# A change to a kernel

A Trainium2 kernel in raw Bass. Each change is traced through the code before it is run; then its result is given, and at the end why.

## The inputs

From the reference program:

~~~python
D_MODEL = 1024
BATCH = 1
SEQ = 1024
DEPTH = 1
DEC_BATCH = 8
DEC_SEQ = 1
PAST_LEN = 4096
PAGE_SIZE = 128
MLA_HEADS = 8
Q_LORA = 384
KV_LORA = 256
QK_NOPE = 64
QK_ROPE = 32
V_HEAD = 64
Q_BLOCK = 128
RET_HEADS = 4
RET_DK = 128
RET_DV = 256
RET_CHUNK = 128
PEER_HEADS = 8
N_KEYS = 128
N_EXPERTS = N_KEYS * N_KEYS
PEER_DQ = 256
PEER_TOPK = 16
PEER_BLOCK = 128
ROPE_BASE = 10000.0
EPS = 1e-6
IN_WIDTH = Q_LORA + KV_LORA + QK_ROPE + 2 * RET_HEADS * RET_DK + 2 * RET_HEADS * RET_DV + 2 * D_MODEL
kernel_name = 'hybrid_mla_retention_peer_step'
_drawn_inputs = setup_inputs
def setup_inputs(seed: int = 0) -> dict:
    key = jax.random.key(seed)
    ks = jax.random.split(key, 24)
    f32 = jnp.float32
    n_pages = PAST_LEN // PAGE_SIZE
    n_phys = (DEC_BATCH * n_pages * 5) // 4
    def nrm(k, shape, scale):
        return jax.random.normal(k, shape, f32) * scale
    def gain(k, shape):
        return 1.0 + 0.02 * jax.random.normal(k, shape, f32)
    page_table = jax.random.permutation(ks[5], n_phys)[: DEC_BATCH * n_pages].reshape(DEC_BATCH, n_pages).astype(jnp.int32)
    return {
        'x_prompt': nrm(ks[0], (BATCH, SEQ, D_MODEL), 1.0),
        'x_sample': nrm(ks[1], (DEC_BATCH, DEC_SEQ, D_MODEL), 1.0),
        'cache_ckv': nrm(ks[2], (DEPTH, n_phys, PAGE_SIZE, KV_LORA), 1.0),
        'cache_krope': nrm(ks[3], (DEPTH, n_phys, PAGE_SIZE, QK_ROPE), 1.0),
        'state_ret': nrm(ks[4], (DEPTH, DEC_BATCH, RET_HEADS, RET_DK, RET_DV), RET_DK ** -0.5),
        'page_table': page_table,
        'attn_norm_g': gain(ks[6], (DEPTH, D_MODEL)),
        'w_in': nrm(ks[7], (DEPTH, D_MODEL, IN_WIDTH), D_MODEL ** -0.5),
        'q_norm_g': gain(ks[8], (DEPTH, Q_LORA)),
        'w_uq': nrm(ks[9], (DEPTH, Q_LORA, MLA_HEADS * (QK_NOPE + QK_ROPE)), Q_LORA ** -0.5),
        'kv_norm_g': gain(ks[10], (DEPTH, KV_LORA)),
        'w_uk': nrm(ks[11], (DEPTH, KV_LORA, MLA_HEADS, QK_NOPE), KV_LORA ** -0.5),
        'w_uv': nrm(ks[12], (DEPTH, KV_LORA, MLA_HEADS, V_HEAD), KV_LORA ** -0.5),
        'ret_norm_g': gain(ks[13], (DEPTH, RET_HEADS * RET_DV)),
        'w_oa': nrm(ks[14], (DEPTH, MLA_HEADS * V_HEAD, D_MODEL), (MLA_HEADS * V_HEAD) ** -0.5),
        'w_ob': nrm(ks[15], (DEPTH, RET_HEADS * RET_DV, D_MODEL), (RET_HEADS * RET_DV) ** -0.5),
        'w_out': nrm(ks[16], (DEPTH, D_MODEL, D_MODEL), D_MODEL ** -0.5),
        'ffn_norm_g': gain(ks[17], (DEPTH, D_MODEL)),
        'peer_w_q': nrm(ks[18], (DEPTH, D_MODEL, PEER_HEADS * PEER_DQ), D_MODEL ** -0.5),
        'peer_sub_keys': nrm(ks[19], (DEPTH, 2, PEER_HEADS, N_KEYS, PEER_DQ // 2), (PEER_DQ // 2) ** -0.5),
        'peer_u': nrm(ks[20], (DEPTH, N_EXPERTS, D_MODEL), D_MODEL ** -0.5),
        'peer_v': nrm(ks[21], (DEPTH, N_EXPERTS, D_MODEL), PEER_HEADS ** -0.5),
        'final_norm_g': gain(ks[22], (D_MODEL,)),
    }
def setup_inputs(seed=0):
    import zlib
    import numpy as np
    out = dict(_drawn_inputs(seed))
    spreads = {}
    factors = {'cache_krope': 2.79,
     'q_norm_g': 8.0,
     'kv_norm_g': 2.738,
     'ret_norm_g': 10.425,
     'final_norm_g': 7.679,
     'ffn_norm_g': 4.343}
    for name, (base, spread) in spreads.items():
        noise = np.random.default_rng([zlib.crc32(name.encode()), seed]).standard_normal(out[name].shape)
        drawn = base * np.exp(spread * noise) if base else spread * noise
        out[name] = __import__('jax').numpy.asarray(drawn.astype(out[name].dtype))
    for name, factor in factors.items():
        out[name] = (out[name] * factor).astype(out[name].dtype)
    return out
~~~

## The kernel

This version passes the check below. Parts that the changes do not touch are left out, as marked.

~~~python
from contextlib import ExitStack
import numpy as np
import concourse.bass as bass
from concourse import mybir
ALU = mybir.AluOpType
ACT = mybir.ActivationFunctionType
F32 = mybir.dt.float32
I32 = mybir.dt.int32
U32 = mybir.dt.uint32
AX = mybir.AxisListType.X
ds = bass.ds
P = 128
EPS = 1e-6
ROPE_BASE = 10000.0
TOPK = 16
NEG = -1e30
GELU_C = float(np.sqrt(2.0 / np.pi))
GELU_A = 0.044715
RSQRT_MAGIC = 1597463007.0
class Signal:
    def __init__(self, sem, per):
        self.sem, self.per = sem, per
    def wait(self, eng, t, k=None):
        value = t * self.per + (self.per if k is None else k)
        if isinstance(value, int) and value <= 0:
            return
        eng.wait_ge(self.sem, value)
class Link:
    def __init__(self, sem):
        self.sem, self.k = sem, 0
    def __call__(self, eng, ins):
        ins.then_inc(self.sem, 1)
        self.k += 1
        eng.wait_ge(self.sem, self.k)
    def mark(self, ins):
        ins.then_inc(self.sem, 1)
        self.k += 1
    def join(self, eng):
        eng.wait_ge(self.sem, self.k)
class Jobs:
    def __init__(self, filled, drained, order, banks, blocks, before=None):
        self.filled, self.drained, self.banks, self.before, self.blocks = filled, drained, banks, before, blocks
        self.at, self.fills, self.total, fills = {}, {}, 0, 0
        for t, name, n in order:
            self.at[t, name], self.fills[t, name] = self.total, fills
            self.total += n
            fills += 0 if name in blocks else n
    def bank(self, t, name, i=0):
        return self.banks[(self.at[t, name] + i) % len(self.banks)]
    def may_fill(self, pe, t, name, i=0):
        j = self.at[t, name] + i
        if self.before is not None and j < len(self.banks):
            pe.wait_ge(self.before.drained, self.before.total)
        if j >= len(self.banks):
            pe.wait_ge(self.drained, j + 1 - len(self.banks))
    def wait_filled(self, eng, t, name, i=0):
        assert name not in self.blocks
        eng.wait_ge(self.filled, self.fills[t, name] + i + 1)
    def wait_drained(self, eng, t, name, i=0):
        if t >= 0:
            eng.wait_ge(self.drained, self.at[t, name] + i + 1)
def program(nc, a, out, const):
    _, SEQ, D = a["x_prompt"].shape
    NB = a["x_sample"].shape[0]
    _, NPHYS, PAGE, KVL = a["cache_ckv"].shape
    ROPE = a["cache_krope"].shape[3]
    _, _, RH, RDK, RDV = a["state_ret"].shape
    NPAGES = a["page_table"].shape[1]
    QL = a["q_norm_g"].shape[1]
    NH = a["w_uk"].shape[2]
    NOPE = a["w_uk"].shape[3]
    VH = a["w_uv"].shape[3]
    _, _, PH, NK, PD = a["peer_sub_keys"].shape
    assert PAGE == P and NK == P and PD == P and RDK == P and D == 1024 and NB == 8
    HD = NOPE + ROPE
    T = SEQ // P
    KC = D // P
    QC = QL // P
    SCALE = float(HD) ** -0.5
    O_CKV, O_KR = QL, QL + KVL
    O_RQ = O_KR + ROPE
    O_RV = O_RQ + 2 * RH * RDK
    O_RG = O_RV + RH * RDV
    O_GA = O_RG + RH * RDV
    RING = 8
    w_in, w_uq, w_oa, w_ob, w_out, w_q = (a[n][0] for n in ("w_in", "w_uq", "w_oa", "w_ob", "w_out", "peer_w_q"))
    BW = 512
    stream = [("linA", w_in, c, min(BW, O_RG - c)) for c in range(0, O_RG, BW)]
    NA = len(stream)
    stream += [("uq", w_uq, c, min(BW, NH * HD - c)) for c in range(0, NH * HD, BW)]
    NU = len(stream) - NA
# ... lines 92 to 97 left out
    WSLOTS = 4
    KPS = 2
# ... lines 100 to 109 left out
    def used_through(t, name, i):
        return sum(load_at[t, name, i])
    with ExitStack() as ctx:
        def sb(name, words, dt=F32):
            return ctx.enter_context(nc.sbuf_tensor(name, [P, words], dt))
        def sem(name):
            return ctx.enter_context(nc.semaphore(name))
        def signal(name, per=1):
            return Signal(sem(name), per)
        def grid(ap, n):
            return ap.rearrange("p (a b) -> p a b", a=n)
# ... lines 121 to 138 left out
        KV = sb("KV", max(NH * SEQ, NPAGES * KVL) + max(T * NH * VH, NPAGES * ROPE + 3072))
        VAT = max(NH * SEQ, NPAGES * KVL)
# ... lines 141 to 155 left out
        WK = sb("WK", max(4 * D, NPAGES * P) + 8)
# ... lines 157 to 189 left out
        def cut(words):
            cuts.append(cuts[-1] + words)
            assert cuts[-1] <= NH * P
            return qt[:, cuts[-2]:cuts[-1]]
# ... lines 194 to 211 left out
        PS = ctx.enter_context(nc.psum_tensor("PS", [P, 8 * 512], F32))
# ... lines 213 to 222 left out
        def prob_groups(t):
            return -(-(t + 1) // 4)
# ... lines 225 to 232 left out
        A = Jobs(sem("act_filled"), sem("act_drained"), a_order, bank[0:3], blocks)
        DJ = Jobs(sem("dve_filled"), sem("dve_drained"),
                 [(t, n, c) for t in range(T) for n, c in (("retA", 1), ("stateU", 1), ("score", NH), ("out", 2), ("pscore", 2))],
                 [PS[:, 4 * 512:6 * 512]], blocks)
        KJ = Jobs(sem("keys_filled"), sem("keys_drained"), [(0, "keys", 4)], bank[0:4], blocks)
# ... lines 238 to 240 left out
        AS = Jobs(sem("s_act_filled"), sem("s_act_drained"), [(0, n, c) for n, c in s_names], bank[0:2], blocks, A)
        DS = Jobs(sem("s_dve_filled"), sem("s_dve_drained"), [(0, "out", 2), (0, "pscore", 2)], [PS[:, 4 * 512:6 * 512]],
# ... lines 243 to 256 left out
        ret_squares = signal("ret_squares")
        ret_rstd = signal("ret_rstd")
        ret_normed = signal("ret_normed", RH)
        ret_gated = signal("ret_gated")
        merged = signal("merged")
        x2_normed = signal("x2_normed")
        q_rstd_in = signal("q_rstd_in")
        top_shifted = signal("top_shifted")
        top_exp = signal("top_exp")
        chosen = signal("chosen")
        committed = signal("committed")
        ckv_stored = sem("ckv_stored")
        fd = Link(sem("front_steps"))
        pdl = Link(sem("expert_steps"))
        gate_pool, gate_dve, gate_pe, gate_sp = (sem(f"{e}_passed") for e in ("pool", "dve", "pe", "sp"))
        row_in = [sem(f"row_arrived{i}") for i in range(RING)]
        u_used = signal("u_used", P)
        v_pe_used = signal("v_pe_used", P // SHARE)
        v_dve_used = signal("v_dve_used", P - P // SHARE)
        NPAIR = PH * TOPK
        STEPS = T * NPAIR + LAG
        turns = []
        for s in range(STEPS):
            turns += [("u", s)] if s < T * NPAIR else []
            turns += [("v", s - LAG)] if s >= LAG else []
        turn_of = {turn: i for i, turn in enumerate(turns)}
        def row_slot(kind, n):
            i = turn_of[kind, n] % RING
            return rows[:, i * D:(i + 1) * D]
        def wait_row(eng, kind, n):
            i = turn_of[kind, n]
            eng.wait_ge(row_in[i % RING], 16 * (i // RING + 1))
        def wait_row_free(eng, i):
            if i < RING:
                return
            kind, n = turns[i - RING]
            if kind == "u":
                eng.wait_ge(u_used.sem, n + 1)
            elif n % SHARE == SHARE - 1:
                eng.wait_ge(v_pe_used.sem, n // SHARE + 1)
            else:
                eng.wait_ge(v_dve_used.sem, n // SHARE + 1)
        gelu_in = signal("gelu_in", PH)
        coefs_ready = signal("coefs_ready", PH)
        diag_ready = signal("diag_ready", P // SHARE)
        gelu_tanh = signal("gelu_tanh", PH)
        sums_read = signal("sums_read", 2)
        y_ready = signal("y_ready")
        y_stored = sem("y_stored")
        state_out = sem("state_out")
        table_in = sem("table_in")
        s_state_in = signal("s_state_in", 16)
        s_state_new = signal("s_state_new")
        s_state_stored = signal("s_state_stored", 16)
        s_masked = signal("s_masked", 2)
        s_outer = signal("s_outer")
        s_oret = signal("s_oret")
        s_oret_added = signal("s_oret_added", 2)
        s_zero = sem("s_zero")
        s_ret_sum = sem("s_ret_sum")
        s_staged = signal("s_staged", 4)
        NCH = NPAGES // 4
# ... lines 319 to 343 left out
        def sp_blocks(sp, t, name):
            for i in range(count[name]):
                n0, k = load_at[t, name, i]
                for n in range(n0, n0 + k):
                    _, _, w, k0, kn, c, wd = loads[n]
                    if n >= WSLOTS:
                        sp.wait_ge(w_used, n + 1 - WSLOTS)
                    at = (n % WSLOTS) * KPS * BW
                    sp.dma_start(wbuf[:, at:at + kn * wd].rearrange("p (k c) -> p k c", k=kn),
                                 w[k0 * P:(k0 + kn) * P, c:c + wd].rearrange("(k p) c -> p k c", p=P)
                                 ).then_inc(w_in_s[n % WSLOTS], 16)
        def sp_rope(sp, t):
            q_roped.wait(sp, t - 1)
            sp.dma_start(ropeb[:, :], const["rope"][ds(t * P, P), :]).then_inc(rope_in.sem, 16)
        def sp_residual(sp, t):
            sp.wait_ge(y_stored, 16 * max(t - 1, 0))
            if t == T:
                sp.dma_start(xr[t % 2][0:NB, :], a["x_sample"].rearrange("b s d -> (b s) d")).then_inc(xr_in.sem, 16)
            else:
                sp.dma_start(xr[t % 2][:, :], a["x_prompt"][0][ds(t * P, P), :]).then_inc(xr_in.sem, 16)
        def sp_front(sp, t, sample=False):
            if not sample:
                committed.wait(sp, t - 1)
                sp.dma_start(maskb[:, 0:(t + 1) * P], const["mask"][:, (T - 1 - t) * P:T * P]).then_inc(mask_in.sem, 16)
# ... lines 368 to 383 left out
            for name in ("oa", "gate", "out", "wq"):
                sp_blocks(sp, t, name)
            if not sample:
                sp_rope(sp, t + 1)
                sp_blocks(sp, t + 1, "linA")
        def sp_store_y(sp, t, n=P):
            y_ready.wait(sp, t)
            dst = (out["y_p"][0][ds(t * P, P), :] if n == P else out["y_s"].rearrange("b s d -> (b s) d"))
            sp.dma_start(dst, xr[t % 2][0:n, :]).then_inc(y_stored, 16)
        def s_state_buf(b):
            return KV[:, VAT + NPAGES * ROPE:VAT + NPAGES * ROPE + RH * RDV]
        def sp_sample(sp):
            pv_done.wait(sp, T - 1)
            def load_state(b):
                sp.dma_start(s_state_buf(b).rearrange("p (h e) -> p h e", h=RH),
                             a["state_ret"][0][ds(b, 1)].rearrange("o h d e -> d (o h) e")).then_inc(s_state_in.sem, 16)
            def load_pages(b, c):
                numbers = [sp.value_load(pages_reg[0:1, ds(b * NPAGES + 4 * c + k, 1)], min_val=0, max_val=NPHYS - 1)
                           for k in range(4)]
                for k, page in enumerate(numbers):
                    p = 4 * c + k
                    sp.dma_start(KV[:, p * KVL:(p + 1) * KVL],
                                 a["cache_ckv"][0][ds(page, 1)].rearrange("o p c -> (o p) c")).then_inc(s_pages[c].sem, 16)
                    sp.dma_start(KV[:, VAT + p * ROPE:VAT + (p + 1) * ROPE],
                                 a["cache_krope"][0][ds(page, 1)].rearrange("o p c -> (o p) c")).then_inc(s_pages[c].sem, 16)
# ... lines 409 to 461 left out
        def pool_gathers(pool):
            for i, (kind, n) in enumerate(turns):
                t, m = divmod(n, NPAIR)
                if kind == "u" and m == 0:
                    chosen.wait(pool, t)
                wait_row_free(pool, i)
                pool.indirect_dma_start(row_slot(kind, n), None, a["peer_u" if kind == "u" else "peer_v"][0],
                                        bass.IndirectOffsetOnAxis(ap=pe_id[t % 2][:, m:m + 1], axis=0)
                                        ).then_inc(row_in[i % RING], 16)
        @block.gpsimd
        def _(pool):
            nc.gpsimd.memset(state[:, :], 0.0).then_inc(zeroed, 1)
            pool.wait_ge(keys_read, 1)
            pool_gathers(pool)
            pool.wait_ge(p_ids, 1)
            for table, places in ((a["peer_u"][0], p_u), (a["peer_v"][0], p_v)):
                for h in range(PH):
                    pool.indirect_dma_start(places[h], None, table, bass.IndirectOffsetOnAxis(ap=p_id[:, h:h + 1], axis=0)
                                            ).then_inc(p_u_in[h] if places is p_u else p_v_in, 16)
        checkpoints = []
        def beside(front, experts, pairs, turns_of_front=FRONT_YIELDS):
            names, done = [], 0
            for i, at_ in enumerate(front):
                upto = min(pairs, (i + 1) * pairs // turns_of_front)
                names.append((at_, upto - done))
                for _ in range(upto - done):
                    next(experts)
                done = upto
            assert len(names) == turns_of_front or pairs == 0, len(names)
            for _ in range(pairs - done):
                next(experts)
            checkpoints.append(names)
        DIAGS = D // P
        def diag(n):
            i = n // SHARE % DIAGS
            return diags[:, i * P:(i + 1) * P]
        def transposes(J, t, pe, name, i, chunks, n=P, m=P):
            J.may_fill(pe, t, name, i)
            b = J.bank(t, name, i)
            for k, src in enumerate(chunks):
                last = nc.tensor.transpose(b[0:m, k * n:(k + 1) * n], src, ident[0:n, 0:n])
            last.then_inc(J.filled, 1)
        def pe_block(pe, J, t, name, i, lhs, bnk=None):
            n0, slots = load_at[t, name, i]
            tj = 0 if t == T else t
            if bnk is None:
                J.may_fill(pe, tj, name, i)
                bnk = J.bank(tj, name, i)[:, 0:loads[n0][6]]
            for n in range(n0, n0 + slots):
                _, _, _, k0, kn, _, wd = loads[n]
                at = (n % WSLOTS) * KPS * BW
                pe.wait_ge(w_in_s[n % WSLOTS], 16 * (n // WSLOTS + 1))
                for j in range(kn):
                    last = nc.tensor.matmul(bnk, lhs[:, (k0 + j) * P:(k0 + j + 1) * P], wbuf[:, at + j * wd:at + (j + 1) * wd],
                                            start=(k0 + j == 0), stop=(n == n0 + slots - 1 and j == kn - 1))
                last.then_inc(w_used, 1)
                if slots == 4 and n == n0 + 1:
                    yield name
            yield name
        def pe_linA(pe, t):
            J, tj = (AS, 0) if t == T else (A, t)
            x_normed.wait(pe, t)
            for i in range(2):
                transposes(J, tj, pe, "xT", i, [xload[:, (4 * i + k) * P:(4 * i + k + 1) * P] for k in range(4)])
            yield "xT"
            J.wait_drained(pe, tj, "xT", 1)
            for i in range(NA):
                yield from pe_block(pe, J, t, "linA", i, xt)
        def pe_front(pe, t, sample=False):
            J, DD = (AS, DS) if sample else (A, DJ)
# ... lines 532 to 536 left out
            transposes(J, tj, pe, "rqT", 0, [rqk[:, h * P:(h + 1) * P] for h in range(RH)])
            if not sample:
                transposes(J, tj, pe, "rkT", 0, [rqk[:, (RH + h) * P:(RH + h + 1) * P] for h in range(RH)])
                J.wait_drained(pe, tj, "ckT")
# ... lines 541 to 595 left out
                def scores(h):
                    DD.may_fill(pe, tj, "score", h)
                    for i in range(0, (t + 1) * P, 512):
                        w = min(512, (t + 1) * P - i)
                        last = nc.tensor.matmul(DD.bank(tj, "score", h)[:, i:i + w], qt[0:HD, h * P:(h + 1) * P],
                                                key_t[0:HD, h, i:i + w], start=True, stop=True)
                    last.then_inc(DD.filled, 1)
# ... lines 603 to 722 left out
        def pe_sample_attention(pe):
            ktb = [KV[:, VAT + NPAGES * ROPE + i * 1536:VAT + NPAGES * ROPE + (i + 1) * 1536] for i in range(2)]
            def attend(b):
                s_staged.wait(pe, b)
                def turn(c):
                    s_pages[c].wait(pe, b)
                    for part in range(3):
                        s_kt_drained.wait(pe, b, 3 * c + part - 2)
                        w = P if part < 2 else ROPE
                        for k in range(4):
                            pg_ = 4 * c + k
                            src = KV[:, pg_ * KVL + part * P:pg_ * KVL + (part + 1) * P] if part < 2 else \
                                KV[:, VAT + pg_ * ROPE:VAT + (pg_ + 1) * ROPE]
                            last = nc.tensor.transpose(bank[part][0:w, k * P:(k + 1) * P], src, ident[:, :])
                        last.then_inc(s_kt_filled.sem, 1)
                def score(c):
                    s_kt_drained.wait(pe, b, 3 * c + 3)
                    s_sc_drained.wait(pe, b, c - 1)
                    if c == 0:
                        s_ot_drained.wait(pe, b, 0)
                    for part in range(3):
                        w = P if part < 2 else ROPE
                        last = nc.tensor.matmul(bank[4 + c % 2][0:NH, :], qs[0:w, part * NH:(part + 1) * NH],
                                                ktb[c % 2][0:w, part * 512:(part + 1) * 512], start=(part == 0), stop=(part == 2))
                    last.then_inc(s_sc_filled.sem, 1)
                turn(0)
                for c in range(NCH):
                    if c + 1 < NCH:
                        turn(c + 1)
                    score(c)
                    yield "page"
# ... lines 754 to 778 left out
                for c in range(2):
                    last = nc.tensor.transpose(bank[4][:, c * NH:(c + 1) * NH], o_lat[0:NH, c * P:(c + 1) * P],
                                               ident[0:NH, 0:NH])
                last.then_inc(s_ot_filled.sem, 1)
            for b in range(NB):
                yield from attend(b)
            s_ot_drained.wait(pe, NB - 1)
            for h in range(NH):
                for c in range(2):
                    last = nc.tensor.matmul(bank[6][0:NB, h * VH:(h + 1) * VH], ota[:, (c * NH + h) * NB:(c * NH + h + 1) * NB],
                                            uv[:, c * 512 + h * VH:c * 512 + (h + 1) * VH], start=(c == 0), stop=(c == 1))
            last.then_inc(s_ov_filled, 1)
        ukt = WK[:, 0:2 * NH * P]
        psq = rt
        def pe_experts(pe):
            for step in range(STEPS):
                n = step - LAG
                if n >= 0 and n % SHARE == SHARE - 1:
                    m = n % NPAIR
                    diag_ready.wait(pe, 0, n // SHARE + 1)
                    wait_row(pe, "v", n)
                    if m == SHARE - 1:
                        sums_read.wait(pe, n // NPAIR - 1)
                    for c in range(2):
                        last = nc.tensor.matmul(bank[3 + 4 * c], diag(n), row_slot("v", n)[:, c * 512:(c + 1) * 512],
                                                start=(m == SHARE - 1), stop=(m == NPAIR - 1))
                    last.then_inc(v_pe_used.sem, 1)
                if step % 2:
                    yield "rows"
        @block.tensor
        def _(pe):
            pe.wait_ge(const_in, 16 * CONST_LOADS)
            pe.wait_ge(setup_in, 16)
            for i in range(4):
                transposes(KJ, 0, pe, "keys", i, [rows[:, (4 * i + k) * P:(4 * i + k + 1) * P] for k in range(4)])
            pe.wait_ge(KJ.drained, 4)
            pe.sem_inc(keys_read, 1)
            for _ in pe_linA(pe, 0):
                pass
            experts = pe_experts(pe)
            beside(pe_front(pe, 0), experts, 0)
            for t in range(1, T):
                beside(pe_front(pe, t), experts, NPAIR // 2)
            beside(pe_front(pe, T, sample=True), experts, (NPAIR + LAG) // 2, SAMPLE_YIELDS)
            committed.wait(pe, T)
            pe.wait_ge(p_built, 2)
# ... lines 825 to 839 left out
        def act_block(act, J, t, tj, name, i, emit):
            if load_at[t, name, i][1] == 4:
                yield name
            act.wait_ge(w_used, used_through(t, name, i))
            emit(J.bank(tj, name, i)).then_inc(J.drained, 1)
            yield name
        def act_drain(act, J, tj, name, i, emit):
            J.wait_filled(act, tj, name, i)
            emit(J.bank(tj, name, i)).then_inc(J.drained, 1)
        copy = nc.scalar.copy
        def act_copy(dst, scale=1.0):
            return lambda b: nc.scalar.activation(dst, b, ACT.Copy, scale=scale)
        def act_gained(act, J, tj, name, i, dst, gain, count=4):
            J.wait_filled(act, tj, name, i)
            b = J.bank(tj, name, i)
            for k in range(count):
                g = count * i + k
                last = nc.scalar.activation(dst[:, g * P:(g + 1) * P], b[:, k * P:(k + 1) * P], ACT.Copy,
                                            scale=gain[:, g:g + 1])
            last.then_inc(J.drained, 1)
        def act_x_load(act, t):
            A.wait_drained(act, t - 1, "wq", 3)
            if t == T:
                act.wait_ge(s_zero, 1)
                act.dma_start(xload[0:NB, :], a["x_sample"].rearrange("b s d -> (b s) d")).then_inc(x_in.sem, 16)
            else:
                act.dma_start(xload, a["x_prompt"][0][ds(t * P, P), :]).then_inc(x_in.sem, 16)
        def act_linA(act, t):
            J, tj = (AS, 0) if t == T else (A, t)
            for i in range(2):
                act_gained(act, J, tj, "xT", i, xt, attn_gain_t)
            yield "xT"
            for i in range(NA):
                wd = stream[i][3]
                yield from act_block(act, J, t, tj, "linA", i,
                                     lambda b: nc.scalar.activation(z[:, i * BW:i * BW + wd], b[:, 0:wd], ACT.Copy))
        def act_front(act, t, sample=False):
            J = AS if sample else A
            tj = 0 if sample else t
            def gained(name, i, dst, gain, count=4):
                act_gained(act, J, tj, name, i, dst, gain, count)
            gained("qlT", 0, t2, q_gain_t, QC)
            act_drain(act, J, tj, "ckT", 0, lambda b: nc.scalar.activation(t2[:, 3 * P:5 * P], b[:, 0:2 * P], ACT.Copy))
            act_drain(act, J, tj, "rqT", 0, lambda b: nc.scalar.activation(rqt, b, ACT.Copy))
            if not sample:
                act_drain(act, J, tj, "rkT", 0, lambda b: nc.scalar.activation(rkt, b, ACT.Copy, scale=float(RDK) ** -0.5))
                act_drain(act, J, tj, "knat", 0, lambda b: nc.scalar.activation(
# ... lines 887 to 981 left out
            for i in range(4):
                act_drain(act, J, tj, "pqT", i, lambda b: nc.scalar.activation(WK[:, 4 * i * P:4 * (i + 1) * P], b, ACT.Copy))
            if not sample:
                act_x_load(act, t + 1)
            yield "pqT"
# ... lines 987 to 1013 left out
        def act_sample_attention(act):
# ... lines 1015 to 1017 left out
            def attend(b):
# ... lines 1019 to 1029 left out
                def keys(c):
                    for part in range(3):
                        w = P if part < 2 else ROPE
                        s_kt_filled.wait(act, b, 3 * c + part + 1)
                        if c >= 2 or part >= 0:
                            s_sc_filled.wait(act, b, c - 1)
                        nc.scalar.activation(ktb[c % 2][0:w, part * 512:(part + 1) * 512], bank[part][0:w, :],
                                             ACT.Copy).then_inc(s_kt_drained.sem, 1)
                def score(c):
                    s_sc_filled.wait(act, b, c + 1)
                    if c == 0:
                        s_pt_filled.wait(act, b, 0)
                    w = 512 if c < NCH else 1
                    nc.scalar.activation(WK[0:NH, c * 512:c * 512 + w], bank[4 + c % 2][0:NH, 0:w],
                                         ACT.Copy).then_inc(s_sc_drained.sem, 1)
# ... lines 1045 to 1068 left out
        V = nc.vector
        def rsqrt(dve, link, x, n, tmp):
            y, u = tmp[:, 0:n], tmp[:, n:2 * n]
            link(dve, V.tensor_scalar(y.bitcast(I32), x.bitcast(I32), -0.5, RSQRT_MAGIC, ALU.mult, ALU.add))
            for _ in range(3):
                link(dve, V.scalar_tensor_tensor(out=u, in0=y, scalar=-0.5, in1=y, op0=ALU.mult, op1=ALU.mult))
                link(dve, V.tensor_tensor(u, u, x, ALU.mult))
                link(dve, V.scalar_tensor_tensor(out=y, in0=u, scalar=1.5, in1=y, op0=ALU.add, op1=ALU.mult))
            return y
        def spread(ap, n, width):
            return ap.unsqueeze(2).broadcast_to([P, n, width])
        def over(ap, n, width):
            return ap.unsqueeze(1).broadcast_to([P, n, width])
        def rotate(dve, link, src, dst, tmp_a, tmp_b, n, half, cos, nsin, sin):
            a4 = tmp_a.rearrange("p (n c d) -> p n c d", n=n, c=2)
            b4 = tmp_b.rearrange("p (n c d) -> p n c d", n=n, c=2)
            link.mark(V.tensor_tensor(a4[:, :, 0, :], src[:, :, 0:half], over(cos, n, half), ALU.mult))
            link.mark(V.tensor_tensor(a4[:, :, 1, :], src[:, :, half:2 * half], over(cos, n, half), ALU.mult))
            link.mark(V.tensor_tensor(b4[:, :, 0, :], src[:, :, half:2 * half], over(nsin, n, half), ALU.mult))
            link(dve, V.tensor_tensor(b4[:, :, 1, :], src[:, :, 0:half], over(sin, n, half), ALU.mult))
            return V.tensor_tensor(dst, tmp_a.rearrange("p (n d) -> p n d", n=n), tmp_b.rearrange("p (n d) -> p n d", n=n), ALU.add)
# ... lines 1090 to 1092 left out
        def top16(dve, link, src, n, width, vals, idx):
            def every(f):
                for g in range(n):
                    link.mark(f(g, src[:, g * width:(g + 1) * width], slice(g * TOPK, g * TOPK + 8), slice(g * TOPK + 8, (g + 1) * TOPK)))
                link.join(dve)
            every(lambda g, s, lo, hi: V.max(vals[:, lo], s))
            yield "top"
            every(lambda g, s, lo, hi: V.max_index(idx[:, lo], vals[:, lo], s))
            yield "top"
            every(lambda g, s, lo, hi: V.match_replace(s, vals[:, lo], s, NEG))
            yield "top"
            every(lambda g, s, lo, hi: V.max(vals[:, hi], s))
            yield "top"
            every(lambda g, s, lo, hi: V.max_index(idx[:, hi], vals[:, hi], s))
            yield "top"
        def dve_x_norm(dve, t):
            link = fd
            x_in.wait(dve, t)
            link(dve, V.tensor_tensor_reduce(out=WK[:, 0:D], in0=xload, in1=xload, scale=1.0, scalar=0.0, op0=ALU.mult,
                                             op1=ALU.add, accum_out=stat[:, 0:1]))
            link(dve, V.tensor_scalar(stat[:, 0:1], stat[:, 0:1], 1.0 / D, EPS, ALU.mult, ALU.add))
            r = rsqrt(dve, link, stat[:, 0:1], 1, nr)
            V.tensor_scalar(xload, xload, r, None, ALU.mult).then_inc(x_normed.sem, 1)
        def dve_front(dve, t, sample=False):
            J, DD = (AS, DS) if sample else (A, DJ)
# ... lines 1118 to 1144 left out
            ret_roped.wait(dve, t)
            if not sample:
                V.tensor_tensor(kd.rearrange("p (h d) -> p h d", h=RH), rqk[:, RH * P:].rearrange("p (h d) -> p h d", h=RH),
                                spread(k_decay[:, :], RH, P), ALU.mult).then_inc(k_decayed.sem, 1)
# ... lines 1149 to 1187 left out
            yield "keys"
            if not sample:
                for h in range(NH):
                    DD.wait_filled(dve, tj, "score", h)
# ... lines 1192 to 1197 left out
                    V.tensor_tensor_reduce(out=sc[h % 2][:, 0:w], in0=DD.bank(tj, "score", h)[:, 0:w], in1=maskb[:, 0:w],
                                           scale=1.0, scalar=NEG * 2, op0=ALU.add, op1=ALU.max,
                                           accum_out=mx[:, h:h + 1]).then_inc(DD.drained, 1)
                    DD.wait_drained(dve, tj, "score", h)
# ... lines 1202 to 1254 left out
            for i, _ in enumerate(top16(dve, link, wide, 2 * PH, P, sv, si)):
                yield "top" if i < 2 else "linA"
                if i == 1:
                    if not sample:
                        dve_x_norm(dve, t + 1)
                    yield "xT"
# ... lines 1261 to 1307 left out
        def A_job_read(dve, t, h):
            A.wait_filled(dve, t, "probT", prob_groups(t) * (h + 1) - 1)
# ... lines 1310 to 1335 left out
        def q_kmb_free(dve):
            AS.wait_drained(dve, 0, "qrT")
        def dve_sample(dve):
            def one(b):
                for c in range(NCH + 1):
                    s_sc_drained.wait(dve, b, c + 1)
                    w = 512 if c < NCH else 1
                    V.tensor_reduce(nr[0:NH, c:c + 1], WK[0:NH, c * 512:c * 512 + w], AX, ALU.max).then_inc(s_max.sem, 1)
                    if c < NCH:
                        yield "page"
                s_max.wait(dve, b, NCH + 1)
                V.tensor_reduce(mx[0:NH, 0:1], nr[0:NH, 0:NCH + 1], AX, ALU.max).then_inc(s_max.sem, 1)
                s_max.wait(dve, b, NCH + 2)
                V.tensor_scalar(nmx[0:NH, 0:1], mx[0:NH, 0:1], -SCALE, None, ALU.mult).then_inc(s_max.sem, 1)
# ... lines 1350 to 1362 left out
        def dve_experts(dve):
            link = pdl
            for step in range(STEPS):
                if step < T * NPAIR:
                    g, k = divmod(step, TOPK)
                    wait_row(dve, "u", step)
                    row, at_ = row_slot("u", step), g % 2 * TOPK + k
                    V.tensor_tensor_reduce(out=row, in0=row, in1=px[:, :], scale=1.0, scalar=0.0, op0=ALU.mult,
                                           op1=ALU.add, accum_out=dots[:, at_:at_ + 1]).then_inc(u_used.sem, 1)
                    if k == TOPK - 1:
                        d = dots[:, g % 2 * TOPK:(g % 2 + 1) * TOPK]
                        u_used.wait(dve, 0, step + 1)
                        link(dve, V.tensor_tensor(ga_[:, :], d, d, ALU.mult))
                        link(dve, V.tensor_scalar(ga_[:, :], ga_[:, :], GELU_A, 1.0, ALU.mult, ALU.add))
                        V.tensor_tensor(ga_[:, :], ga_[:, :], d, ALU.mult).then_inc(gelu_in.sem, 1)
                if step % TOPK == 1 and TOPK < step <= T * NPAIR + 1:
                    g = step // TOPK - 1
                    t, h = divmod(g, PH)
                    d, c = (x[:, g % 2 * TOPK:(g % 2 + 1) * TOPK] for x in (dots, gcoef))
                    gelu_tanh.wait(dve, 0, g + 1)
                    link(dve, V.scalar_tensor_tensor(out=ga_[:, :], in0=gb_[:, :], scalar=1.0, in1=d, op0=ALU.add, op1=ALU.mult))
                    diag_ready.wait(dve, 0, (g - 1) * TOPK // SHARE)
                    v_dve_used.wait(dve, 0, (g - 1) * TOPK // SHARE)
                    V.scalar_tensor_tensor(out=c, in0=ga_[:, :], scalar=0.5, in1=pg[t % 2][:, h * TOPK:(h + 1) * TOPK],
                                           op0=ALU.mult, op1=ALU.mult).then_inc(coefs_ready.sem, 1)
                n = step - LAG
                if n >= 0 and n % SHARE != SHARE - 1:
                    g, k = divmod(n, TOPK)
                    y = xr[g // PH % 2]
                    coefs_ready.wait(dve, 0, g + 1)
                    wait_row(dve, "v", n)
                    v_dve_used.wait(dve, 0, n // SHARE)
                    V.scalar_tensor_tensor(out=y[:, :], in0=row_slot("v", n), scalar=gcoef[:, g % 2 * TOPK + k:g % 2 * TOPK + k + 1],
                                           in1=y[:, :], op0=ALU.mult, op1=ALU.add).then_inc(v_dve_used.sem, 1)
                if n >= 0 and n % NPAIR == NPAIR - 1 and n + 1 == T * NPAIR:
                    dve_finish(dve, n // NPAIR)
                if n >= NPAIR and n % NPAIR == 0:
                    dve_finish(dve, n // NPAIR - 1)
                if step % 2:
                    yield "rows"
        def dve_finish(dve, t):
            y = xr[t % 2]
            v_dve_used.wait(dve, t)
            v_pe_used.wait(dve, t)
            for c in range(2):
                h = slice(c * 512, (c + 1) * 512)
                pdl.mark(V.tensor_tensor(y[:, h], y[:, h], bank[3 + 4 * c], ALU.add))
            pdl.join(dve)
            for c in range(2):
                h = slice(c * 512, (c + 1) * 512)
                V.tensor_tensor_reduce(out=bank[3 + 4 * c], in0=y[:, h], in1=y[:, h], scale=1.0, scalar=0.0, op0=ALU.mult,
                                       op1=ALU.add, accum_out=fin[:, c:c + 1]).then_inc(sums_read.sem, 1)
            sums_read.wait(dve, t)
            dve_final_norm(dve, pdl, y, P)
        def dve_experts_sample(dve):
            link = pdl
            y = xr[T % 2]
            V.tensor_copy(p_owner.rearrange("p (b k) -> p b k", b=NB),
                          ident[0:NB, 0:NB].unsqueeze(2).broadcast_to([NB, NB, TOPK])).then_inc(p_built, 1)
            V.tensor_copy(p_rank.rearrange("p (b k) -> p b k", b=NB),
                          ident[0:TOPK, 0:TOPK].unsqueeze(1).broadcast_to([TOPK, NB, TOPK])).then_inc(p_built, 1)
# ... lines 1424 to 1454 left out
        def dve_final_norm(dve, link, y, n):
            link(dve, V.tensor_tensor(fin[0:n, 0:1], fin[0:n, 0:1], fin[0:n, 1:2], ALU.add))
            link(dve, V.tensor_scalar(fin[0:n, 0:1], fin[0:n, 0:1], 1.0 / D, EPS, ALU.mult, ALU.add))
            r = rsqrt(dve, link, fin[0:n, 0:1], 1, fin[0:n, 2:4])
            V.scalar_tensor_tensor(out=y[0:n, :], in0=y[0:n, :], scalar=r, in1=final_gain[0:n, :], op0=ALU.mult,
                                   op1=ALU.mult).then_inc(y_ready.sem, 1)
        def dve_commit(dve, t):
            x2_normed.wait(dve, t)
            u_used.wait(dve, t - 1)
            V.tensor_copy(px[:, :], xn2).then_inc(committed.sem, 1)
            committed.wait(dve, t)
        def act_experts(act):
            for step in range(STEPS):
                if step % TOPK == 0 and TOPK <= step <= T * NPAIR:
                    g = step // TOPK - 1
                    gelu_in.wait(act, 0, g + 1)
                    nc.scalar.activation(gb_[:, :], ga_[:, :], ACT.Tanh, scale=GELU_C).then_inc(gelu_tanh.sem, 1)
                n = step - LAG + 1
                if 0 <= n < T * NPAIR and n % SHARE == SHARE - 1:
                    g, k = divmod(n, TOPK)
                    coefs_ready.wait(act, 0, g + 1)
                    if n // SHARE + 1 > DIAGS:
                        act.wait_ge(v_pe_used.sem, n // SHARE + 1 - DIAGS)
                    nc.scalar.activation(diag(n), ident[:, :], ACT.Copy, scale=gcoef[:, g % 2 * TOPK + k:g % 2 * TOPK + k + 1]
                                         ).then_inc(diag_ready.sem, 1)
                if step % 2:
                    yield "rows"
        @block.scalar
        def _(act):
            act.wait_ge(const_in, 16 * CONST_LOADS)
            for i in range(4):
                KJ.wait_filled(act, 0, "keys", i)
                nc.scalar.activation(keys_t[:, 4 * i * P:4 * (i + 1) * P], KJ.bank(0, "keys", i), ACT.Copy).then_inc(KJ.drained, 1)
            for _ in act_linA(act, 0):
                pass
            experts = act_experts(act)
            beside(act_front(act, 0), experts, 0)
            for t in range(1, T):
                beside(act_front(act, t), experts, NPAIR // 2)
            beside(act_front(act, T, sample=True), experts, (NPAIR + LAG) // 2, SAMPLE_YIELDS)
            act.wait_ge(p_spread, 1)
            nc.scalar.activation(p_x[:, :], PS[:, 6 * 512:8 * 512], ACT.Copy).then_inc(p_rows_out, 1)
# ... lines 1497 to 1499 left out
        def _(dve):
# ... lines 1501 to 1503 left out
            beside(dve_front(dve, 0), experts, 0)
            dve_commit(dve, 0)
            for t in range(1, T):
                beside(dve_front(dve, t), experts, NPAIR // 2)
                dve_commit(dve, t)
            V.memset(oret, 0.0).then_inc(s_zero, 1)
            beside(dve_front(dve, T, sample=True), experts, (NPAIR + LAG) // 2, SAMPLE_YIELDS)
            dve_commit(dve, T)
            dve_experts_sample(dve)
        third = len(checkpoints) // 3
        assert checkpoints[:third] == checkpoints[third:2 * third] == checkpoints[2 * third:]
FRONT_YIELDS = 64
SAMPLE_YIELDS = 128
CORNER = ((0, 1, 16, 0), (1, 3, 8, 16), (4, 4, 4, 40), (8, 8, 1, 56))
NCAND = 64
LIN_A_YIELDS = ("xT",) + ("linA",) * 12
CONST_LOADS = 16
SHARE = 2
LAG = 20
_INS = ['x_prompt', 'x_sample', 'cache_ckv', 'cache_krope', 'state_ret', 'page_table', 'attn_norm_g', 'w_in', 'q_norm_g',
        'w_uq', 'kv_norm_g', 'w_uk', 'w_uv', 'ret_norm_g', 'w_oa', 'w_ob', 'w_out', 'ffn_norm_g', 'peer_w_q',
        'peer_sub_keys', 'peer_u', 'peer_v', 'final_norm_g']
def _constants(seq, past, rope, rdk, rh, nb):
    f = np.float32
    t = seq // P
    pos = np.concatenate([np.arange(seq), np.full(P, past)]).astype(f)
    def angles(d):
        inv = (f(ROPE_BASE) ** (-np.arange(0, d, 2, dtype=f) / f(d))).astype(f)
        ang = (pos[:, None] * inv[None, :]).astype(f).astype(np.float64)
        return [np.cos(ang), -np.sin(ang), np.sin(ang)]
    lg = np.log1p(-np.exp2(-5.0 - np.arange(rh, dtype=f)).astype(f)).astype(np.float64)
    i = np.arange(P)
    rel = i[None, :] - i[:, None]
    decay = np.where(rel[:, None, :] >= 0, np.exp(np.maximum(rel, 0)[:, None, :] * lg[None, :, None]), 0.0)
    q_decay = np.broadcast_to(np.exp((i[None, :] + 1.0) * lg[:, None])[None], (P, rh, P))
# ... lines 1539 to 1551 left out
def kernel(**inputs):
# ... lines 1553 to 1558 left out
    for name in _INS:
        x = _np.ascontiguousarray(inputs[name])
        arrays[f"in_{name}_dram"] = x
        args[name] = nc.dram_tensor(f"in_{name}_dram", x.shape, _mybir.dt.from_np(x.dtype), kind="ExternalInput").ap()
# ... lines 1563 to 1569 left out
    for name, x in tables.items():
        arrays[f"const_{name}_dram"] = x
        const[name] = nc.dram_tensor(f"const_{name}_dram", x.shape, _mybir.dt.from_np(x.dtype), kind="ExternalInput").ap()
# ... lines 1573 to 1575 left out
    out = {n: nc.dram_tensor(f"out_{n}_dram", s, _mybir.dt.from_np(_np.dtype("float32")), kind="ExternalOutput").ap()
# ... lines 1577 to 1581 left out
~~~

## The check

Each version is built for the chip and then run in the instruction-level simulator with its race detector on. The run must end, and the outputs must be finite and agree with the reference within bounds. A version can fail by a data race, a semaphore race, a deadlock, NaN or inf, wrong values, a read of memory that it has not written, or a refusal by the build. The simulator fills memory that was never written with NaN and refuses most reads of bytes that still belong to an earlier tile.

## Change 1, to the kernel above

~~~diff
--- before.py
+++ after.py
@@ -271,9 +271,16 @@
         gate_pool, gate_dve, gate_pe, gate_sp = (sem(f"{e}_passed") for e in ("pool", "dve", "pe", "sp"))
         row_in = [sem(f"row_arrived{i}") for i in range(RING)]
         u_used = signal("u_used", P)
-        v_pe_used = signal("v_pe_used", P // SHARE)
-        v_dve_used = signal("v_dve_used", P - P // SHARE)
+        v_pe_used = signal("v_pe_used")
+        v_dve_used = signal("v_dve_used")
         NPAIR = PH * TOPK
+        on_pe = []
+        for n in range(T * NPAIR):
+            turn = (n + LAG) % NPAIR // 2
+            busy = n + LAG < (T - 1) * NPAIR and any(a <= turn < b for a, b in VECTOR_TURNS)
+            on_pe.append(busy or n % 2 == 1)
+        pe_before = [sum(on_pe[:n]) for n in range(T * NPAIR + 1)]
+        dve_before = [n - pe_before[n] for n in range(T * NPAIR + 1)]
         STEPS = T * NPAIR + LAG
         turns = []
         for s in range(STEPS):
@@ -292,13 +299,13 @@
             kind, n = turns[i - RING]
             if kind == "u":
                 eng.wait_ge(u_used.sem, n + 1)
-            elif n % SHARE == SHARE - 1:
-                eng.wait_ge(v_pe_used.sem, n // SHARE + 1)
+            elif on_pe[n]:
+                eng.wait_ge(v_pe_used.sem, pe_before[n + 1])
             else:
-                eng.wait_ge(v_dve_used.sem, n // SHARE + 1)
+                eng.wait_ge(v_dve_used.sem, dve_before[n + 1])
         gelu_in = signal("gelu_in", PH)
         coefs_ready = signal("coefs_ready", PH)
-        diag_ready = signal("diag_ready", P // SHARE)
+        diag_ready = signal("diag_ready")
         gelu_tanh = signal("gelu_tanh", PH)
         sums_read = signal("sums_read", 2)
         y_ready = signal("y_ready")
@@ -493,7 +500,7 @@
             checkpoints.append(names)
         DIAGS = D // P
         def diag(n):
-            i = n // SHARE % DIAGS
+            i = pe_before[n] % DIAGS
             return diags[:, i * P:(i + 1) * P]
         def transposes(J, t, pe, name, i, chunks, n=P, m=P):
             J.may_fill(pe, t, name, i)
@@ -793,15 +800,16 @@
         def pe_experts(pe):
             for step in range(STEPS):
                 n = step - LAG
-                if n >= 0 and n % SHARE == SHARE - 1:
-                    m = n % NPAIR
-                    diag_ready.wait(pe, 0, n // SHARE + 1)
+                if n >= 0 and on_pe[n]:
+                    first = n - n % NPAIR
+                    start, stop = pe_before[n] == pe_before[first], pe_before[n + 1] == pe_before[first + NPAIR]
+                    diag_ready.wait(pe, 0, pe_before[n + 1])
                     wait_row(pe, "v", n)
-                    if m == SHARE - 1:
+                    if start:
                         sums_read.wait(pe, n // NPAIR - 1)
                     for c in range(2):
                         last = nc.tensor.matmul(bank[3 + 4 * c], diag(n), row_slot("v", n)[:, c * 512:(c + 1) * 512],
-                                                start=(m == SHARE - 1), stop=(m == NPAIR - 1))
+                                                start=start, stop=stop)
                     last.then_inc(v_pe_used.sem, 1)
                 if step % 2:
                     yield "rows"
@@ -1381,17 +1389,17 @@
                     d, c = (x[:, g % 2 * TOPK:(g % 2 + 1) * TOPK] for x in (dots, gcoef))
                     gelu_tanh.wait(dve, 0, g + 1)
                     link(dve, V.scalar_tensor_tensor(out=ga_[:, :], in0=gb_[:, :], scalar=1.0, in1=d, op0=ALU.add, op1=ALU.mult))
-                    diag_ready.wait(dve, 0, (g - 1) * TOPK // SHARE)
-                    v_dve_used.wait(dve, 0, (g - 1) * TOPK // SHARE)
+                    diag_ready.wait(dve, 0, pe_before[max(g - 1, 0) * TOPK])
+                    v_dve_used.wait(dve, 0, dve_before[max(g - 1, 0) * TOPK])
                     V.scalar_tensor_tensor(out=c, in0=ga_[:, :], scalar=0.5, in1=pg[t % 2][:, h * TOPK:(h + 1) * TOPK],
                                            op0=ALU.mult, op1=ALU.mult).then_inc(coefs_ready.sem, 1)
                 n = step - LAG
-                if n >= 0 and n % SHARE != SHARE - 1:
+                if n >= 0 and not on_pe[n]:
                     g, k = divmod(n, TOPK)
                     y = xr[g // PH % 2]
                     coefs_ready.wait(dve, 0, g + 1)
                     wait_row(dve, "v", n)
-                    v_dve_used.wait(dve, 0, n // SHARE)
+                    v_dve_used.wait(dve, 0, dve_before[n])
                     V.scalar_tensor_tensor(out=y[:, :], in0=row_slot("v", n), scalar=gcoef[:, g % 2 * TOPK + k:g % 2 * TOPK + k + 1],
                                            in1=y[:, :], op0=ALU.mult, op1=ALU.add).then_inc(v_dve_used.sem, 1)
                 if n >= 0 and n % NPAIR == NPAIR - 1 and n + 1 == T * NPAIR:
@@ -1402,8 +1410,8 @@
                     yield "rows"
         def dve_finish(dve, t):
             y = xr[t % 2]
-            v_dve_used.wait(dve, t)
-            v_pe_used.wait(dve, t)
+            v_dve_used.wait(dve, 0, dve_before[(t + 1) * NPAIR])
+            v_pe_used.wait(dve, 0, pe_before[(t + 1) * NPAIR])
             for c in range(2):
                 h = slice(c * 512, (c + 1) * 512)
                 pdl.mark(V.tensor_tensor(y[:, h], y[:, h], bank[3 + 4 * c], ALU.add))
@@ -1470,11 +1478,11 @@
                     gelu_in.wait(act, 0, g + 1)
                     nc.scalar.activation(gb_[:, :], ga_[:, :], ACT.Tanh, scale=GELU_C).then_inc(gelu_tanh.sem, 1)
                 n = step - LAG + 1
-                if 0 <= n < T * NPAIR and n % SHARE == SHARE - 1:
+                if 0 <= n < T * NPAIR and on_pe[n]:
                     g, k = divmod(n, TOPK)
                     coefs_ready.wait(act, 0, g + 1)
-                    if n // SHARE + 1 > DIAGS:
-                        act.wait_ge(v_pe_used.sem, n // SHARE + 1 - DIAGS)
+                    if pe_before[n + 1] > DIAGS:
+                        act.wait_ge(v_pe_used.sem, pe_before[n + 1] - DIAGS)
                     nc.scalar.activation(diag(n), ident[:, :], ACT.Copy, scale=gcoef[:, g % 2 * TOPK + k:g % 2 * TOPK + k + 1]
                                          ).then_inc(diag_ready.sem, 1)
                 if step % 2:
@@ -1518,7 +1526,7 @@
 NCAND = 64
 LIN_A_YIELDS = ("xT",) + ("linA",) * 12
 CONST_LOADS = 16
-SHARE = 2
+VECTOR_TURNS = ((0, 7), (47, 51), (63, 64))
 LAG = 20
 _INS = ['x_prompt', 'x_sample', 'cache_ckv', 'cache_krope', 'state_ret', 'page_table', 'attn_norm_g', 'w_in', 'q_norm_g',
         'w_uq', 'kv_norm_g', 'w_uk', 'w_uv', 'ret_norm_g', 'w_oa', 'w_ob', 'w_out', 'ffn_norm_g', 'peer_w_q',
~~~

### Trace

1. Hunks in order:
   - Signals: `v_pe_used` and `v_dve_used` change from 64 per block to 1 per increment. New lists `on_pe`, `pe_before`, `dve_before`.
   - `wait_row_free`: release values for the 8-slot `rows` ring come from the lists.
   - `diag_ready`: per becomes 1. `diag(n)`: slot is `pe_before[n] % DIAGS`.
   - `pe_experts`: which pairs multiply into banks 3 and 7, their start/stop flags and waits.
   - `dve_experts`: the guards on `gcoef` reuse, and which pairs Vector adds into `xr`.
   - `dve_finish`: two waits. `act_experts`: which diagonals are built, and the slot wait.
   - `SHARE` goes and `VECTOR_TURNS` comes.

2. Schedule numbers. T=8, NPAIR=128, STEPS=1044. `busy` needs n+20 < 896 and (n+20)%128//2 in 0..6, 47..50 or 63. As n%128 this is 108..121, 74..81 and 106..107. Together they give 74..81 and the run 106..121. Odd n always stay on the PE, so Tensor and Scalar do a superset of their former work and only Vector loses pairs. Both lists have 1025 entries, and the largest index is 1024 (`first + NPAIR` for the last block, `(t + 1) * NPAIR` in finish). That is in bounds.

3. Do the new names damage others? `a` in `any(a <= turn < b for a, b in VECTOR_TURNS)` is local to the generator expression, so the input dict `a` survives. The integer `turn` is shadowed by the later inner `def turn(c)` and by the comprehension for `turn_of`. `VECTOR_TURNS` is a module name resolved when `program` is called. Every printed use of `SHARE` is rewritten. The omitted ranges cannot be inspected for another use.

4. Diagonal slots. The PE pair with ordinal q has `pe_before[n]` = q-1 and slot (q-1)%8. Scalar waits, when q > 8, for `v_pe_used` ≥ q-8. Trip q=9 goes to slot 0 and waits for 1, the user of slot 0 at q=1. In the run 106..121, n=114 is eight ordinals after n=106, and both have one slot; the wait names exactly that matmul. The increment sits on the last of the two matmuls, and matmuls complete in program order according to the Trainium skill's page on TensorE, so the first matmul's read is covered too. PE waits `diag_ready` ≥ `pe_before[n + 1]` = q, which is that diagonal's own increment.

5. Accumulation flags. For block start n=128t, (n+20)%128=20, turn 10, not busy and even, so it belongs to Vector. The first PE pair is 128t+1, where `pe_before[n] == pe_before[first]` is true; the next PE pair has it false. The last pair 128t+127 is odd, so stop falls there. Each block has one start, which overwrites banks 3 and 7. It waits `sums_read` at 2t, so the Vector reads and writes of those banks for block t-1 are over. For t=0 the value is zero and no wait is needed.

6. `dve_finish(t-1)` runs at DVE step 128t+20 and waits `pe_before[128t]`. PE reached pair 128t-1 at step 128t+19. The PE start for block t is at step 128t+21, after that count. The PE cannot have passed the requested value into the same banks, as it is held by `sums_read`. On the Vector side `dve_before[128t]` counts every add into the old `xr` half. Pair 128t, already issued, goes to the other half.

7. Row ring. Turn i reuses the slot of turn i-8. For a v pair n on PE, `pe_before[n + 1]` counts through n; on Vector, `dve_before[n + 1]` does. Example n=74, even and busy: PE reads its row, and the gather waits on PE, not Vector. Each `row_in` slot still has exactly one consumer, selected by the same `on_pe[n]` in both places, so the following DMA's increment is ordered after that consumer's wait.

8. `gcoef` halves. Writing group g destroys group g-2, whose pairs are n < 16(g-1). Guards are `pe_before[16(g-1)]` diagonals made and `dve_before[16(g-1)]` adds made. g=0 would index negatively, but `max(g - 1, 0)` gives 0 and `Signal.wait` returns. g=2 waits both counts at n=16, 8 and 8, as formerly. PE reads the diagonal rather than `gcoef`, so its reads need no guard here.

9. Does Vector lose a wait that something else used? Every Vector v pair waits `coefs_ready` ≥ g+1. This also orders the coefficient instruction's read of `ga_` before the next `ga_` write. That read is at step 16g+17 and the next write at step 16g+31. For g%8=7 the pairs 112..121 move to the PE, leaving offsets 10..15. Is one Vector pair left before the write? n%128=122 has (122+20)%128=14, turn 7, outside `(0, 7)`, and is even. It runs at step 16g+30 and waits `coefs_ready`, one step before the write. For group 74..81, the neighbouring even pairs 64..72 wait for the lower group; in the upper group, 82 is at 16g+22. So the fence survives everywhere.

10. Vector's own chain on `xr`: pair n waits `dve_before[n]`, all earlier adds. After the run, n=122 waits for the add of n=104 through the count, with no gap. `dots`: its half is reused at step 16g+32, after the linked read at 16g+17 and after the `gelu_tanh` wait. `gb_` is read by the linked instruction before the next `gelu_in`. These stand without any moved wait.

11. Deadlock question: Scalar may now wait for a nearer matmul. Scalar handles n at step n+19 and needs ordinal q-8, which is at best pair n-8, PE step n+12. That is seven steps back. PE pair n at step n+20 needs Scalar step n+19, same or previous turn. Scalar's coefficients come from step 16g+17, before 16g+19. The coefficient write at 16g+17 needs diagonals through n=16g-17, Scalar step 16g+2. A gather needs the ring four steps back. All edges point backwards in the shared turn order, and `beside` yields are unchanged (`if step % 2`), so no cycle forms.

12. Tail. Scalar's n reaches 1024 on step 1043, and `0 <= n < T * NPAIR` short-circuits before `on_pe[n]`. From step 896 only odd n are PE pairs. The final `dve_finish(7)` waits on totals at index 1024, which both engines reach: 512 plus 12 extra per full block on PE, less for the first steps where n < 0.

13. Values. Operands have the same shapes and memories as before.

14. Hidden lines (for example those around the sample hand-over) might wait on the three rescaled signals; nothing printed shows that, and the verdict does not rest on it. The `ga_` rewrite after the run 112..121 is closed by `coefs_ready.wait(dve, 0, g + 1)` at pair 122, and also by `u_used.wait(dve, 0, step + 1)` directly before it. Diagonal slot reuse is closed by `act.wait_ge(v_pe_used.sem, pe_before[n + 1] - DIAGS)`. No printed fault was found; the forecast is a pass.

Verdict before the run: it passes the check (chance of passing: 88 in 100).

### Result

The version passed the check.

## Why change 1 passed

A near version deadlocked:

~~~text
DeadlockException: Deadlock detected!
simulate(): machine quiescent with 21 timeline(s) still parked — deadlock:
  core 0 I-12226: parked on SemWait { wait: SyncWait { sync_type: semaphore, id: 115, ant_name: Some("dve_drained"), wait_mode: sem_ge_imm, wait_value: Some(19), wait_reg: None }, receive_overhead_ns: 29 }
  core 0 I-21423: parked on SemWait { wait: SyncWait { sync_type: semaphore, id: 130, ant_name: Some("max_ready"), wait_mode: sem_ge_imm, wait_value: Some(11), wait_reg: None }, receive_overhead_ns: 8 }
[cut]
~~~

From that version to this one:

~~~diff
--- before.py
+++ after.py
@@ -1390,6 +1390,6 @@
                     gelu_tanh.wait(dve, 0, g + 1)
                     link(dve, V.scalar_tensor_tensor(out=ga_[:, :], in0=gb_[:, :], scalar=1.0, in1=d, op0=ALU.add, op1=ALU.mult))
-                    diag_ready.wait(dve, 0, pe_before[(g - 1) * TOPK])
-                    v_dve_used.wait(dve, 0, dve_before[(g - 1) * TOPK])
+                    diag_ready.wait(dve, 0, pe_before[max(g - 1, 0) * TOPK])
+                    v_dve_used.wait(dve, 0, dve_before[max(g - 1, 0) * TOPK])
                     V.scalar_tensor_tensor(out=c, in0=ga_[:, :], scalar=0.5, in1=pg[t % 2][:, h * TOPK:(h + 1) * TOPK],
                                            op0=ALU.mult, op1=ALU.mult).then_inc(coefs_ready.sem, 1)
~~~

The tightest place is the guard on reuse of a `gcoef` half in `dve_experts`. For the first group, g = 0, `(g - 1) * TOPK` is -16. In the original kernel it was halved to -8 and passed to `Signal.wait`, where `if isinstance(value, int) and value <= 0: return` skipped the wait. Once the number became a list index, that protection was gone. `pe_before` and `dve_before` hold 1025 entries, so `[-16]` reads entry 1009: 581 diagonals and 428 Vector adds.

The near version therefore makes Vector wait at step 17 for `diag_ready` ≥ 581. Scalar builds no diagonal before `coefs_ready` reaches 1, and the coefficient instruction that increments it stands behind that wait. That is a cycle on every schedule. The visible message lines name `dve_drained` ≥ 19 and `max_ready` ≥ 11. Those are likely downstream: step 17 runs inside block 1, and Vector drains the score job awaited there. The line parked on `diag_ready` is not among those printed.

`max(g - 1, 0) * TOPK` gives index 0 and count 0, so both waits return. For g = 1 it also gives 0, and from g = 2 it gives the true counts, 8 and 8 first. The deciding rule is from the code, with Python's negative indexing.

On a chip. No chip run of this version is shown, and a pass in the simulator leaves that open.

The trace in hindsight. The forecast was right. Step 8 decided it: "g=0 would index negatively, but `max(g - 1, 0)` gives 0". It did not work out the value a negative index would read.

Step 12 is false in "less for the first steps where n < 0". The lists start at n = 0 and block 0 has all 12 extra pairs. The shortfall is at the end: blocks 0 to 5 have 12 each, block 6 has 5, block 7 none, giving 512 + 77 = 589 PE pairs.

Steps 3 and 14 left open uses of `SHARE` or the rescaled signals in lines left out; the pass shows none that broke this run.

To carry over. When a closed-form wait count becomes a list lookup, evaluate the index on the first trip. A negative count that the wait helper used to skip becomes a read from the end of the list, and can demand a count not yet reachable.
